# A change to a kernel

A Trainium2 kernel in Tile for eight cores. Each change is traced through the code before it is run; then its result is given, and at the end why.

## The inputs

From the reference program:

~~~python
D_MODEL = 1024
BATCH = 1
SEQ = 256
DEPTH = 1
MIX_WIDTH = D_MODEL
MOBA_HEAD_DIM = 64
MOBA_WIDTH = MIX_WIDTH // 2
MOBA_HEADS = MOBA_WIDTH // MOBA_HEAD_DIM
MOBA_BLOCK = 256
MOBA_TOPK = 3
MOBA_Q_CHUNK = 64
GDN_HEAD_DIM = 128
GDN_WIDTH = MIX_WIDTH - MOBA_WIDTH
GDN_HEADS = GDN_WIDTH // GDN_HEAD_DIM
GDN_CONV = 4
GDN_CHUNK = 64
N_GROUPS = 4
EXPERTS_PER_GROUP = 8
EXPERT_TOPK = 2
EXPERT_FF = D_MODEL // 4
RMS_EPS = 1e-6
IN_SPLITS = (MOBA_WIDTH, MOBA_WIDTH, MOBA_WIDTH, 3 * GDN_WIDTH, GDN_WIDTH, GDN_HEADS, GDN_HEADS)
IN_PROJ_WIDTH = 3 * MOBA_WIDTH + 4 * GDN_WIDTH + 2 * GDN_HEADS
kernel_name = 'hybrid_moba_gdn_hmoe'
_drawn_inputs = setup_float32
def setup_float32(seed: int = 0) -> dict:
    key = jax.random.key(0)
    ks = jax.random.split(key, 16)
    f32 = jnp.float32
    D = D_MODEL
    x = jax.random.normal(ks[0], (BATCH, SEQ, D), f32)
    attn_norm = 1.0 + 0.02 * jax.random.normal(ks[1], (DEPTH, D), f32)
    w_in = jax.random.normal(ks[2], (DEPTH, D, IN_PROJ_WIDTH), f32) * D ** -0.5
    conv_w = jax.random.normal(ks[3], (DEPTH, GDN_CONV, 3 * GDN_WIDTH), f32) * GDN_CONV ** -0.5
    A_log = jnp.log(jax.random.uniform(ks[4], (DEPTH, GDN_HEADS), f32, 1.0, 16.0))
    dt = jnp.exp(jax.random.uniform(ks[5], (DEPTH, GDN_HEADS), f32, np.log(1e-3), np.log(1e-1)))
    dt_bias = dt + jnp.log(-jnp.expm1(-dt))
    gdn_norm = 1.0 + 0.02 * jax.random.normal(ks[6], (DEPTH, GDN_HEAD_DIM), f32)
    w_out = jax.random.normal(ks[7], (DEPTH, MIX_WIDTH, D), f32) * MIX_WIDTH ** -0.5
    ffn_norm = 1.0 + 0.02 * jax.random.normal(ks[8], (DEPTH, D), f32)
    w_group = jax.random.normal(ks[9], (DEPTH, D, N_GROUPS), f32) * D ** -0.5
    w_router = jax.random.normal(ks[10], (DEPTH, D, N_GROUPS * EXPERTS_PER_GROUP), f32) * D ** -0.5
    w_gate = jax.random.normal(ks[11], (DEPTH, N_GROUPS, EXPERTS_PER_GROUP, D, EXPERT_FF), f32) * D ** -0.5
    w_up = jax.random.normal(ks[12], (DEPTH, N_GROUPS, EXPERTS_PER_GROUP, D, EXPERT_FF), f32) * D ** -0.5
    w_down = jax.random.normal(ks[13], (DEPTH, N_GROUPS, EXPERTS_PER_GROUP, EXPERT_FF, D), f32) * EXPERT_FF ** -0.5
    final_norm = 1.0 + 0.02 * jax.random.normal(ks[14], (D,), f32)
    return {'x': x, 'attn_norm': attn_norm, 'w_in': w_in, 'conv_w': conv_w, 'A_log': A_log,
            'dt_bias': dt_bias, 'gdn_norm': gdn_norm, 'w_out': w_out, 'ffn_norm': ffn_norm,
            'w_group': w_group, 'w_router': w_router, 'w_gate': w_gate, 'w_up': w_up,
            'w_down': w_down, 'final_norm': final_norm}
def setup_float32(seed=0):
    import zlib
    import numpy as np
    out = dict(_drawn_inputs(seed))
    spreads = {}
    factors = {'gdn_norm': 3.486, 'final_norm': 8.219, 'ffn_norm': 3.303}
    for name, (base, spread) in spreads.items():
        noise = np.random.default_rng([zlib.crc32(name.encode()), seed]).standard_normal(out[name].shape)
        drawn = base * np.exp(spread * noise) if base else spread * noise
        out[name] = __import__('jax').numpy.asarray(drawn.astype(out[name].dtype))
    for name, factor in factors.items():
        out[name] = (out[name] * factor).astype(out[name].dtype)
    return out
def setup_inputs():
    return {k: jnp.asarray(v).astype(jnp.bfloat16) for k, v in setup_float32(0).items()}
~~~

## The kernel

This version passes the check below. Parts that the changes do not touch are left out, as marked.

~~~python
import ml_dtypes
import numpy as np
import concourse.bass as bass
from concourse import mybir
F32 = mybir.dt.float32
BF = mybir.dt.bfloat16
FH = mybir.dt.float16
OP = mybir.AluOpType
AF = mybir.ActivationFunctionType
AX = mybir.AxisListType
ET = mybir.EngineType
GROUP = [list(range(8))]
NEG = -1.0e30
CAP = 64
EPS = 1e-6
def input_shard_spec():
    return {
        "w_gate": (None, ("core_a", "core_b"), "hbm", None, None),
        "w_up": (None, ("core_a", "core_b"), "hbm", None, None),
        "w_down": (None, ("core_a", "core_b"), "hbm", None, None),
    }
def _const_tables():
# ... lines 23 to 40 left out
def kernel(tc, ins, outs):
# ... lines 42 to 45 left out
    ctab = nc.inline_tensor(carr)
    itab = nc.inline_tensor(np.eye(128).astype(ml_dtypes.bfloat16))
    def mm(o, l, r, start=True, stop=True):
        t.matmul(o, lhsT=l, rhs=r, start=start, stop=stop)
    with tc.sbuf_pool(name="sb", bufs=1) as sb:
        def T(name, shape, dt=F32):
            return sb.tile(shape, dt, name=name)
        id_ = T("id_", [128, 128], BF)
        ident = id_[:]
        x_nat = T("x_nat", [128, 2, 1024], BF)
        ct = T("ct", list(carr.shape), BF)
        vec = T("vec", [28, 128], BF)
        w_k = T("w_k", [128, 8, 128], BF)
        w_q = T("w_q", [128, 8, 128], BF)
        w_v = T("w_v", [128, 8, 128], BF)
        w_n = T("w_n", [128, 8, 136], BF)
        w_m = T("w_m", [128, 8, 128], BF)
        adr = T("adr", [128, 2, 4], BF)
        gnr = T("gnr", [128, 64], BF)
        wr = T("wr", [128, 8, 36], BF)
# ... lines 66 to 76 left out
        cvw = ins["conv_w"][0]
        def wload(eng, dst, off, n):
            eng.dma_start(out=dst, in_=w_in[:, :, bass.ds(off, n)])
        with tc.manual_schedule(engines={ET.SP, ET.Activation, ET.Pool}):
# ... lines 81 to 83 left out
            nc.scalar.dma_start(out=vec[0:8], in_=ins["attn_norm"][0].rearrange("(k p) -> k p", p=128))
# ... lines 85 to 87 left out
            nc.gpsimd.dma_start(out=vec[8:16], in_=ins["ffn_norm"][0].rearrange("(k p) -> k p", p=128))
# ... lines 89 to 95 left out
            nc.scalar.dma_start(out=ct[:], in_=ctab[:, :])
            wload(nc.sync, w_q[:], 1536 + h128, 128)
            wload(nc.sync, w_v[:], 2560 + h128, 128)
            for i in range(3):
                nc.gpsimd.dma_start(out=vec[16 + 4 * i : 20 + 4 * i], in_=cvw[:, bass.ds(512 * i + h128, 128)])
            wload(nc.sync, w_m[:, :, 0:64], pid * 64, 64)
            wload(nc.sync, w_m[:, :, 64:128], 512 + pid * 64, 64)
            nc.gpsimd.dma_start(out=gnr[:], in_=ins["gdn_norm"][0:1, bass.ds(half * 64, 64)].partition_broadcast(128))
# ... lines 104 to 106 left out
            for a in range(2):
                nc.sync.dma_start(out=w_o[64 * a : 64 * a + 64], in_=wov[a][:, :, bass.ds(pid * 128, 128)])
            nc.gpsimd.dma_start(out=wr[:, :, 0:4], in_=ins["w_group"][0].rearrange("(k p) c -> p k c", p=128))
            nc.gpsimd.dma_start(out=wr[:, :, 4:36], in_=ins["w_router"][0].rearrange("(k p) c -> p k c", p=128))
# ... lines 111 to 116 left out
        def C(name, a=0, n=None):
            o, w = coff[name]
            return ct[:, o + a : o + (n if n is not None else w)]
        nhalf = T("nhalf", [128, 2])
# ... lines 121 to 123 left out
        ones = T("ones", [128, 128], BF)
        v.memset(ones[:], 1.0)
        ones32 = T("ones32", [128, 128])
        v.memset(ones32[:], 1.0)
        raws = {}
        for nm in ("gk", "gq", "gv"):
            raws[nm] = T("raw_" + nm, [128, 260])
            v.memset(raws[nm][:, 0:4], 0.0)
        warm = T("warm", [128, 1])
        s.activation(warm[:], ones32[:, 0:1], AF.Tanh)
        def pow_(o, i, e=nhalf):
            g.tensor_tensor(o, i, e[:, 0 : i.shape[1]], OP.pow)
        with tc.psum_pool(name="ps", bufs=8) as ps:
            def P(name, shape=None, dt=F32):
                return ps.tile(shape or [128, 512], dt, name=name, tag="b")
            ssx = T("ssx", [128, 2])
# ... lines 140 to 142 left out
            rx = T("rx", [128, 2])
            v.tensor_scalar(ssx[:], ssx[:], 1.0 / 1024, EPS, OP.mult, OP.add)
            pow_(rx[:], ssx[:])
# ... lines 146 to 149 left out
            xh = T("xh", [128, 8, 256], BF)
# ... lines 151 to 155 left out
            for k in range(8):
# ... lines 157 to 159 left out
            idz = T("idz", [128, 256])
            id32 = idz[:, 0:128]
            v.memset(idz[:, 128:256], 0.0)
            v.tensor_copy(id32, ident)
            dr = T("dr", [128, 2, 128])
            for tt in range(2):
                v.tensor_scalar(dr[:, tt], id32, rx[:, tt : tt + 1], None, OP.mult)
            def projT(name, w):
                p = P(name)
                for i, xx in enumerate((xh, xl)):
                    for k in range(8):
                        mm(p[:, 0:256], w[:, k], xx[:, k], start=i + k == 0, stop=i == 1 and k == 7)
                return p
            pgk = projT("pgk", w_k)
            rbp = P("rbp")
            mm(rbp[:, 0:256], ones32[:], dr[:].rearrange("p a b -> p (a b)"))
            RB = T("RB", [128, 256])
            s.activation(RB[:], rbp[:, 0:256], AF.Copy)
            pvec2 = P("pvec2", [128, 64], BF)
            t.transpose(pvec2[:, 0:28], vec[:], id_[0:28, 0:28])
            vf = T("vf", [128, 20])
            v.tensor_copy(vf[:], pvec2[:, 8:28])
            fnf = vf[:, 0:8]
            cwf = vf[:, 8:20]
            v.tensor_tensor(raws["gk"][:, 4:260], pgk[:, 0:256], RB[:], OP.mult)
# ... lines 185 to 189 left out
            zv = T("zv", [128, 2, 136])
            for tt in range(2):
                s.activation(zv[:, tt], pnat[:, tt * 136 : tt * 136 + 136], AF.Copy, scale=rx[:, tt : tt + 1])
            id16 = T("id16", [128, 128], FH)
            g.tensor_copy(id16[:], ident)
            adf = T("adf", [128, 2, 1])
            v.tensor_copy(adf[:], adr[:, :, bass.ds(head, 1)])
            mA = T("mA", [128, 2])
            eA = T("eA", [128, 1])
            s.activation(eA[:], adf[:, 0], AF.Exp)
            v.tensor_scalar(mA[:], eA[:].to_broadcast([128, 2]), -1.0, None, OP.mult)
            acts = {}
            def conv(i, nm):
                rw = raws[nm]
                c = T("c_" + nm, [128, 256])
                v.tensor_scalar(c[:], rw[:, 1:257], cwf[:, 4 * i : 4 * i + 1], None, OP.mult)
                for j in range(1, 4):
                    v.scalar_tensor_tensor(c[:], rw[:, 1 + j : 257 + j], cwf[:, 4 * i + j : 4 * i + j + 1], c[:], OP.mult, OP.add)
                return c
            def silu2(nm, c):
                th = T("th_" + nm, [128, 256])
                s.activation(th[:], c[:], AF.Tanh, scale=0.5)
                a = T("a_" + nm, [128, 256])
                v.scalar_tensor_tensor(a[:], th[:], 1.0, c[:], OP.add, OP.mult)
                acts[nm] = a
                return a
            ck = conv(1, "gk")
            ks = silu2("gk", ck)
            ab = T("ab", [128, 2, 2])
            for j in range(2):
                v.tensor_copy(ab[:, j].unsqueeze(2), zv[:, :, bass.ds(head + (128 + 4 * j), 1)])
# ... lines 221 to 226 left out
            v.tensor_scalar(gm[:, 0], gm[:, 0], 1.0, None, OP.add)
            dec = T("dec", [128, 2])
            g.tensor_tensor(dec[:], gm[:, 0], mA[:], OP.pow)
            v.tensor_tensor(dec[:], dec[:], gm[:, 1], OP.mult)
            dd = T("dd", [128, 2, 128])
            for tt in range(2):
                v.tensor_scalar(dd[:, tt], id32, dec[:, tt : tt + 1], None, OP.mult)
            tb = T("tb", [128, 2])
            s.activation(tb[:], ab[:, 1], AF.Tanh, scale=0.5)
            bsel = T("bsel", [128, 2])
            v.tensor_scalar(bsel[:], tb[:], 1.0, 0.5, OP.add, OP.mult)
            rg = P("rg")
            mm(rg[:, 0:256], ones32[:], dd[:].rearrange("p a b -> p (a b)"))
            E = T("E", [128, 384])
            v.tensor_tensor_scan(E[:, 0:256], rg[:, 0:256], idz[:], 0.0, OP.mult, OP.add)
            v.tensor_tensor_scan(E[:, 256:384], rg[:, 128:256], id32, 0.0, OP.mult, OP.add)
# ... lines 243 to 245 left out
            ksq = T("ksq", [128, 256])
            s.activation(ksq[:], ks[:], AF.Square)
            for tt in range(2):
                mm(kk[:, 384 + tt : 385 + tt], ksq[:, tt * 128 : tt * 128 + 128], ones32[:, 0:1])
            nk = T("nk", [128, 2])
# ... lines 251 to 254 left out
            Nh = [T(f"Nh{i}", [128, 128], FH) for i in range(2)]
            N = T("N", [128, 384])
            v.scalar_tensor_tensor(N[:, 0:256], kk[:, 0:256], fk[:, 0:1], E[:, 0:256], OP.mult, OP.mult)
            v.scalar_tensor_tensor(N[:, 256:384], kk[:, 256:384], fk[:, 1:2], E[:, 256:384], OP.mult, OP.mult)
            Nd = [N[:, 0:128], N[:, 256:384]]
# ... lines 260 to 265 left out
            PQ = T("PQ", [128, 384])
# ... lines 267 to 269 left out
            st = {}
            def f_q():
                p = projT("pgq", w_q)
                v.tensor_tensor(raws["gq"][:, 4:260], p[:, 0:256], RB[:], OP.mult)
                silu2("gq", conv(0, "gq"))
            def f_v():
                p = projT("pgv", w_v)
                v.tensor_tensor(raws["gv"][:, 4:260], p[:, 0:256], RB[:], OP.mult)
                silu2("gv", conv(2, "gv"))
            def f_nat():
                st["mv"] = zv
                zt = T("zt", [128, 2, 64])
                s.activation(zt[:], zv[:, :, 64:128], AF.Tanh, scale=0.5)
                v.scalar_tensor_tensor(zg[:], zt[:], 1.0, zv[:, :, 64:128], OP.add, OP.mult)
                gnf = T("gnf", [128, 64])
                g.tensor_scalar(gnf[:], gnr[:], 0.5, 0.0, OP.mult, OP.add)
                g.tensor_tensor(zg[:], zg[:], gnf[:].unsqueeze(1).to_broadcast([128, 2, 64]), OP.mult)
            def f_m():
                p = projT("pm", w_m)
                qT = T("qT", [64, 256])
                kT = T("kT", [64, 256])
                v.tensor_tensor(qT[:], p[0:64, 0:256], RB[0:64], OP.mult)
                v.tensor_tensor(kT[:], p[64:128, 0:256], RB[64:128], OP.mult)
                st["q"], st["k"] = qT, kT
            def f_qk():
                qs = acts["gq"]
                p = P("qk")
                mm(p[:, 0:256], ks[:, 0:128], qs[:])
                mm(p[:, 256:384], ks[:, 128:256], qs[:, 128:256])
                qsq = T("qsq", [128, 256])
                s.activation(qsq[:], qs[:], AF.Square)
                for tt in range(2):
                    mm(p[:, 384 + tt : 385 + tt], qsq[:, tt * 128 : tt * 128 + 128], ones32[:, 0:1])
                v.tensor_scalar(eq[:], p[:, 384:386], 128 * EPS / 4, 128 * EPS * EPS, OP.mult, OP.add)
                v.scalar_tensor_tensor(PQ[:, 0:256], p[:, 0:256], fk[:, 0:1], E[:, 0:256], OP.mult, OP.mult)
                v.scalar_tensor_tensor(PQ[:, 256:384], p[:, 256:384], fk[:, 1:2], E[:, 256:384], OP.mult, OP.mult)
            def f_vt():
                vs = acts["gv"]
                p = P("vtp")
                for tt in range(2):
                    t.transpose(p[:, tt * 128 : tt * 128 + 128], vs[:, tt * 128 : tt * 128 + 128], id32)
                    s.activation(vn[:, tt], p[:, tt * 128 : tt * 128 + 128], AF.Copy, scale=sk[:, tt : tt + 1])
            def f_sc():
                qT, kT = st["q"], st["k"]
                sc = P("sc")
                mm(sc[:, 0:128], qT[:, 0:128], kT[:, 0:128], stop=False)
                mm(sc[:, 0:128], ident, C("causal"), start=False)
                mm(sc[:, 128:256], qT[:, 128:256], kT[:, 0:128])
                mm(sc[:, 256:384], qT[:, 128:256], kT[:, 128:256], stop=False)
                mm(sc[:, 256:384], ident, C("causal"), start=False)
                mx = T("mx", [128, 2])
                v.tensor_reduce(mx[:, 0:1], sc[:, 0:128], AX.X, OP.max)
                v.tensor_reduce(mx[:, 1:2], sc[:, 128:384], AX.X, OP.max)
                nmx = T("nmx", [128, 2])
                v.tensor_scalar(nmx[:], mx[:], -0.125, None, OP.mult)
                pe_ = T("pe_", [128, 384])
                rs = T("rs", [128, 2])
                s.activation(pe_[:, 0:128], sc[:, 0:128], AF.Exp, bias=nmx[:, 0:1], scale=0.125, accum_out=rs[:, 0:1])
                s.activation(pe_[:, 128:384], sc[:, 128:384], AF.Exp, bias=nmx[:, 1:2], scale=0.125, accum_out=rs[:, 1:2])
                rr = T("rr", [128, 2])
                v.reciprocal(rr[:], rs[:])
                st["pe"], st["rr"] = pe_, rr
            def f_pt():
                ptp = P("ptp")
                for b in range(3):
                    t.transpose(ptp[:, b * 128 : b * 128 + 128], st["pe"][:, b * 128 : b * 128 + 128], id32)
                pT = T("pT", [128, 384])
                s.activation(pT[:], ptp[:, 0:384], AF.Copy)
                st["pT"] = pT
            def f_pv():
                pT, mv, rr = st["pT"], st["mv"], st["rr"]
                p = P("pam")
                mm(p[:, 0:64], pT[:, 0:128], mv[:, 0, 0:64])
                mm(p[:, 64:128], pT[:, 128:256], mv[:, 0, 0:64], stop=False)
                mm(p[:, 64:128], pT[:, 256:384], mv[:, 1, 0:64], start=False)
                for tt in range(2):
                    v.tensor_scalar(nat[:, tt, 0:64], p[:, tt * 64 : tt * 64 + 64], rr[:, tt : tt + 1], None, OP.mult)
# ... lines 347 to 351 left out
            def f_wc1():
                wrf = T("wrf", [128, 8, 36])
                g.tensor_tensor(wrf[:], wr[:], fnf.unsqueeze(2).to_broadcast([128, 8, 36]), OP.mult)
                g.tensor_copy(wrh[:], wrf[:])
                g.tensor_tensor(wrl[:], wrf[:], wrh[:], OP.subtract)
                g.tensor_copy(wsl[:, 0:1], wrh[:, bass.ds(pid, 1)])
                g.tensor_copy(wsl[:, 1:2], wrl[:, bass.ds(pid, 1)])
                p = P("wrp", [128, 8, 128], BF)
                for k in range(8):
                    t.transpose(p[:, k], w_row[:, k * 128 : k * 128 + 128], ident)
                wrT = T("wrT", [128, 8, 128], BF)
                s.activation(wrT[:], p[:], AF.Copy)
                st["wrT"] = wrT
                p2 = P("xsp", [128, 1024], BF)
                for tt in range(2):
                    t.transpose(p2[:, tt * 128 : tt * 128 + 128], x_sl[:, tt], ident)
                v.tensor_copy(xsT[:], p2[:, 0:256])
            def f_wc2():
                p = P("wcp")
                for i, w in enumerate((wrh, wrl)):
                    for k in range(8):
                        mm(p[:, 0:36], st["wrT"][:, k], w[:, k], start=i + k == 0, stop=i == 1 and k == 7)
                v.tensor_copy(Wc[:], p[:, 0:36])
            fill = [f_q, f_v, f_qk, f_nat, f_vt, f_m, f_sc, f_pt, f_pv, f_wc1, f_wc2]
            def filler(n=1):
                for _ in range(n):
                    if fill:
                        fill.pop(0)()
            def evac(name, p, i, neg=False):
                a = T(f"{name}_{i}", [128, 256], FH)
                if i == 0:
                    if neg:
                        v.tensor_scalar(a[:], p[:, 0:256], -1.0, None, OP.mult)
                    else:
                        v.tensor_copy(a[:], p[:, 0:256])
                else:
                    s.activation(a[:], p[:, 0:256], AF.Copy, scale=-1.0 if neg else 1.0)
                return a[:, 0:128], a[:, 128:256]
            i16 = id16[:]
            N8, N8T, IN8T, N32T, N128T = [None] * 2, [None] * 2, [None] * 2, [None] * 2, [None] * 2
            for i in range(2):
                ntp = P(f"ntp{i}", [128, 128], FH)
                t.transpose(ntp[:, 0:128], Nh[i][:], i16)
# ... lines 395 to 397 left out
                v.tensor_tensor(N8T[i], ntp[:, 0:128], C("m8T"), OP.mult)
                g.tensor_tensor(IN8T[i], i16, N8T[i], OP.subtract)
                v.tensor_tensor(N32T[i], ntp[:, 0:128], C("m32T"), OP.mult)
                v.tensor_tensor(N128T[i], ntp[:, 0:128], C("m128T"), OP.mult)
# ... lines 402 to 407 left out
            filler()
# ... lines 409 to 422 left out
            for lv, NT in (("a", N32T), ("b", N128T)):
                M, Q = [0, 0], [0, 0]
# ... lines 425 to 445 left out
            R, Z = [0, 0], [0, 0]
# ... lines 447 to 462 left out
            while fill:
                filler()
# ... lines 465 to 468 left out
            mm(pu[:, 128:256], N[:, 128:256], u0[:])
            z1 = T("z1", [128, 128])
            v.tensor_tensor(z1[:], vn[:, 1], pu[:, 128:256], OP.subtract)
            po = P("po")
            mm(po[:, 0:128], PQ[:, 0:128], u0[:])
            pu1 = P("pu1")
            mm(pu1[:, 0:128], Z[1][:], z1[:])
            mm(po[:, 128:256], PQ[:, 128:256], u0[:], stop=False)
            u1 = T("u1", [128, 128])
            v.tensor_copy(u1[:], pu1[:, 0:128])
            mm(po[:, 128:256], PQ[:, 256:384], u1[:], start=False)
# ... lines 480 to 483 left out
            for tt in range(2):
                c = slice(tt, tt + 1)
                s.activation(jo[:, tt], po[:, tt * 128 : tt * 128 + 128], AF.Square, accum_out=so[:, c])
                v.tensor_scalar(so[:, c], so[:, c], 1.0 / 128, eq[:, c], OP.mult, OP.add)
                pow_(ro[:, c], so[:, c])
                v.scalar_tensor_tensor(nat[:, tt, 64:128], po[:, bass.ds(half * 64 + tt * 128, 64)], ro[:, c], zg[:, tt], OP.mult, OP.mult)
                t.transpose(pmx[:, tt * 128 : tt * 128 + 128], nat[:, tt], id32)
            mix = T("mix", [128, 256], BF)
            v.tensor_copy(mix[:], pmx[:, 0:256])
            mixf = T("mixf", [128, 256])
# ... lines 494 to 535 left out
            L = T("L", [128, 2, 36])
# ... lines 537 to 553 left out
            mm(pp[:, 4:8], ones[:], mke[:, 0], stop=False)
# ... lines 555 to 558 left out
            G = T("G", [128, 2, 4, CAP], BF)
# ... lines 560 to 570 left out
        with tc.psum_pool(name="pm", bufs=4) as pm, tc.psum_pool(name="py", bufs=1) as py:
            def PM(name, shape=None, dt=F32):
                return pm.tile(shape or [128, 512], dt, name=name, tag="m")
# ... lines 574 to 594 left out
            W = T("W", [128, 2, 4, CAP], BF)
# ... lines 596 to 600 left out
            yp = [[py.tile([128, 512], F32, name=f"yp{a}{b}") for b in range(2)] for a in range(2)]
            hid = T("hid", [128, 4, 2, CAP], BF)
            ye = T("ye", [128, 2, 1024], BF)
            WT = T("WT", [128, 2, 2, 128], BF)
# ... lines 605 to 674 left out
~~~

## The check

Each version is built for the chip and then run in the instruction-level simulator with its race detector on. The run must end, and the outputs must be finite and agree with the reference within bounds. A version can fail by a data race, a semaphore race, a deadlock, NaN or inf, wrong values, a read of memory that it has not written, or a refusal by the build. The simulator fills memory that was never written with NaN and refuses most reads of bytes that still belong to an earlier tile. Tile gives a tile its slot at its first write; tiles of one tag take their slots in the order in which the code first writes them, while other ready work may be reordered; a deadlock over slots is found when the kernel is built.

## Change 1, to the kernel above

~~~diff
--- before.py
+++ after.py
@@ -54,7 +54,7 @@
         ident = id_[:]
         x_nat = T("x_nat", [128, 2, 1024], BF)
         ct = T("ct", list(carr.shape), BF)
-        vec = T("vec", [28, 128], BF)
+        vec = T("vec", [16, 128], BF)
         w_k = T("w_k", [128, 8, 128], BF)
         w_q = T("w_q", [128, 8, 128], BF)
         w_v = T("w_v", [128, 8, 128], BF)
@@ -74,18 +74,19 @@
         w_in = ins["w_in"][0].rearrange("(k p) c -> p k c", p=128)
         wov = ins["w_out"][0].rearrange("(a r p) c -> a p r c", a=2, p=64)
         fnv = ins["final_norm"].rearrange("(q c) -> q c", q=4)
-        cvw = ins["conv_w"][0]
         def wload(eng, dst, off, n):
             eng.dma_start(out=dst, in_=w_in[:, :, bass.ds(off, n)])
+        cvs = T("cvs", [12, 512], BF)
         with tc.manual_schedule(engines={ET.SP, ET.Activation, ET.Pool}):
             nc.sync.dma_start(out=x_nat[:, 0], in_=xv[0])
             nc.scalar.dma_start(out=id_[:], in_=itab[:, :])
             nc.scalar.dma_start(out=x_nat[:, 1], in_=xv[1])
-            nc.scalar.dma_start(out=vec[0:8], in_=ins["attn_norm"][0].rearrange("(k p) -> k p", p=128))
+            nc.sync.dma_start(out=vec[0:8], in_=ins["attn_norm"][0].rearrange("(k p) -> k p", p=128))
             wload(nc.gpsimd, w_n[:, :, 128:136], 3584, 8)
             nc.gpsimd.dma_start(out=adr[:, 0], in_=ins["A_log"][0:1, :].partition_broadcast(128))
             nc.gpsimd.dma_start(out=adr[:, 1], in_=ins["dt_bias"][0:1, :].partition_broadcast(128))
-            nc.gpsimd.dma_start(out=vec[8:16], in_=ins["ffn_norm"][0].rearrange("(k p) -> k p", p=128))
+            for i in range(3):
+                nc.scalar.dma_start(out=cvs[4 * i : 4 * i + 4], in_=ins["conv_w"][0][:, 512 * i : 512 * i + 512])
             pid = nc.partition_id()
             head = pid // 2
             half = pid % 2
@@ -93,21 +94,20 @@
             wload(nc.sync, w_k[:], 2048 + h128, 128)
             wload(nc.sync, w_n[:, :, 64:128], 3072 + pid * 64, 64)
             wload(nc.sync, w_n[:, :, 0:64], 1024 + pid * 64, 64)
-            nc.scalar.dma_start(out=ct[:], in_=ctab[:, :])
             wload(nc.sync, w_q[:], 1536 + h128, 128)
+            nc.sync.dma_start(out=ct[:], in_=ctab[:, :])
             wload(nc.sync, w_v[:], 2560 + h128, 128)
-            for i in range(3):
-                nc.gpsimd.dma_start(out=vec[16 + 4 * i : 20 + 4 * i], in_=cvw[:, bass.ds(512 * i + h128, 128)])
             wload(nc.sync, w_m[:, :, 0:64], pid * 64, 64)
             wload(nc.sync, w_m[:, :, 64:128], 512 + pid * 64, 64)
+            nc.gpsimd.dma_start(out=vec[8:16], in_=ins["ffn_norm"][0].rearrange("(k p) -> k p", p=128))
             nc.gpsimd.dma_start(out=gnr[:], in_=ins["gdn_norm"][0:1, bass.ds(half * 64, 64)].partition_broadcast(128))
             nc.sync.dma_start(out=w_row[0:64], in_=ins["w_out"][0][bass.ds(pid * 64, 64), :])
             nc.sync.dma_start(out=w_row[64:128], in_=ins["w_out"][0][bass.ds(512 + pid * 64, 64), :])
             nc.sync.dma_start(out=x_sl[:], in_=ins["x"][0].rearrange("(t p) d -> p t d", p=128)[:, :, bass.ds(pid * 128, 128)])
+            nc.gpsimd.dma_start(out=wr[:, :, 0:4], in_=ins["w_group"][0].rearrange("(k p) c -> p k c", p=128))
+            nc.gpsimd.dma_start(out=wr[:, :, 4:36], in_=ins["w_router"][0].rearrange("(k p) c -> p k c", p=128))
             for a in range(2):
                 nc.sync.dma_start(out=w_o[64 * a : 64 * a + 64], in_=wov[a][:, :, bass.ds(pid * 128, 128)])
-            nc.gpsimd.dma_start(out=wr[:, :, 0:4], in_=ins["w_group"][0].rearrange("(k p) c -> p k c", p=128))
-            nc.gpsimd.dma_start(out=wr[:, :, 4:36], in_=ins["w_router"][0].rearrange("(k p) c -> p k c", p=128))
             for e in range(4):
                 nc.sync.dma_start(out=wg[:, e], in_=ins["w_gate"][0, 0, e].rearrange("(k p) f -> p k f", p=128))
                 nc.sync.dma_start(out=wu[:, e], in_=ins["w_up"][0, 0, e].rearrange("(k p) f -> p k f", p=128))
@@ -117,146 +117,166 @@
         def C(name, a=0, n=None):
             o, w = coff[name]
             return ct[:, o + a : o + (n if n is not None else w)]
+        ones = T("ones", [128, 512], BF)
+        v.memset(ones[:], 1.0)
+        ones32 = T("ones32", [128, 128])
+        v.memset(ones32[:], 1.0)
         nhalf = T("nhalf", [128, 2])
         v.memset(nhalf[:], -0.5)
         phalf = T("phalf", [128, 2])
         v.memset(phalf[:], 0.5)
-        ones = T("ones", [128, 128], BF)
-        v.memset(ones[:], 1.0)
-        ones32 = T("ones32", [128, 128])
-        v.memset(ones32[:], 1.0)
         raws = {}
         for nm in ("gk", "gq", "gv"):
             raws[nm] = T("raw_" + nm, [128, 260])
             v.memset(raws[nm][:, 0:4], 0.0)
+        idz = T("idz", [128, 256])
+        id32 = idz[:, 0:128]
+        v.memset(idz[:, 128:256], 0.0)
         warm = T("warm", [128, 1])
         s.activation(warm[:], ones32[:, 0:1], AF.Tanh)
         def pow_(o, i, e=nhalf):
             g.tensor_tensor(o, i, e[:, 0 : i.shape[1]], OP.pow)
-        with tc.psum_pool(name="ps", bufs=8) as ps:
+        psA = tc.psum_pool(name="ps", bufs=8)
+        with psA as ps, tc.manual_schedule(engines={ET.PE, ET.Activation, ET.DVE, ET.Pool}):
             def P(name, shape=None, dt=F32):
                 return ps.tile(shape or [128, 512], dt, name=name, tag="b")
+            def warmup(n, name):
+                p = P(name)
+                for _ in range(n):
+                    mm(p[:], ones[:, 0:128], ones[:])
+            warmup(6, "wu0")
+            v.tensor_copy(id32, ident)
             ssx = T("ssx", [128, 2])
             junk = T("junk", [128, 2, 1024], BF)
             s.activation(junk[:, 0], x_nat[:, 0], AF.Square, accum_out=ssx[:, 0:1])
             v.scalar_tensor_tensor(junk[:, 1], x_nat[:, 1], 1.0, x_nat[:, 1], OP.mult, OP.mult, accum_out=ssx[:, 1:2])
-            rx = T("rx", [128, 2])
-            v.tensor_scalar(ssx[:], ssx[:], 1.0 / 1024, EPS, OP.mult, OP.add)
-            pow_(rx[:], ssx[:])
             pvec = P("pvec", [128, 64], BF)
             t.transpose(pvec[:, 0:8], vec[0:8], id_[0:8, 0:8])
             anf = T("anf", [128, 8])
             v.tensor_copy(anf[:], pvec[:, 0:8])
+            v.tensor_scalar(ssx[:], ssx[:], 1.0 / 1024, EPS, OP.mult, OP.add)
+            rx = T("rx", [128, 2])
+            pow_(rx[:], ssx[:])
+            id16 = T("id16", [128, 128], FH)
+            g.tensor_copy(id16[:], ident)
             xh = T("xh", [128, 8, 256], BF)
             xl = T("xl", [128, 8, 256], BF)
             xTp = [P(f"xTp{i}", [128, 2, 256], BF) for i in range(4)]
             for k in range(8):
                 for tt in range(2):
                     t.transpose(xTp[k // 2][:, k % 2, tt * 128 : tt * 128 + 128], x_nat[:, tt, k * 128 : k * 128 + 128], ident)
+            dr = T("dr", [128, 2, 128])
             for k in range(8):
                 s.activation(xh[:, k], xTp[k // 2][:, k % 2], AF.Copy, scale=anf[:, k : k + 1])
             for k in range(8):
                 v.scalar_tensor_tensor(xl[:, k], xTp[k // 2][:, k % 2], anf[:, k : k + 1], xh[:, k], OP.mult, OP.subtract)
-            idz = T("idz", [128, 256])
-            id32 = idz[:, 0:128]
-            v.memset(idz[:, 128:256], 0.0)
-            v.tensor_copy(id32, ident)
-            dr = T("dr", [128, 2, 128])
-            for tt in range(2):
-                v.tensor_scalar(dr[:, tt], id32, rx[:, tt : tt + 1], None, OP.mult)
-            def projT(name, w):
-                p = P(name)
-                for i, xx in enumerate((xh, xl)):
-                    for k in range(8):
-                        mm(p[:, 0:256], w[:, k], xx[:, k], start=i + k == 0, stop=i == 1 and k == 7)
-                return p
-            pgk = projT("pgk", w_k)
+                if k == 4:
+                    for tt in range(2):
+                        v.tensor_scalar(dr[:, tt], id32, rx[:, tt : tt + 1], None, OP.mult)
+            def projT(p, w, xx, i, ks_=range(8)):
+                for k in ks_:
+                    mm(p[:, 0:256], w[:, k], xx[:, k], start=i + k == 0, stop=i == 1 and k == 7)
+            RB = T("RB", [128, 256])
+            pgk = P("pgk")
+            projT(pgk, w_k, xh, 0)
             rbp = P("rbp")
             mm(rbp[:, 0:256], ones32[:], dr[:].rearrange("p a b -> p (a b)"))
-            RB = T("RB", [128, 256])
             s.activation(RB[:], rbp[:, 0:256], AF.Copy)
+            projT(pgk, w_k, xl, 1)
+            v.tensor_tensor(raws["gk"][:, 4:260], pgk[:, 0:256], RB[:], OP.mult)
+            cv = T("cv", [12, 128], BF)
+            v.tensor_copy(cv[:], cvs[:, bass.ds(h128, 128)])
             pvec2 = P("pvec2", [128, 64], BF)
-            t.transpose(pvec2[:, 0:28], vec[:], id_[0:28, 0:28])
-            vf = T("vf", [128, 20])
-            v.tensor_copy(vf[:], pvec2[:, 8:28])
-            fnf = vf[:, 0:8]
-            cwf = vf[:, 8:20]
-            v.tensor_tensor(raws["gk"][:, 4:260], pgk[:, 0:256], RB[:], OP.mult)
+            t.transpose(pvec2[:, 0:12], cv[:], id_[0:12, 0:12])
+            t.transpose(pvec2[:, 12:28], vec[:], id_[0:16, 0:16])
+            vf = T("vf", [128, 28])
+            v.tensor_copy(vf[:], pvec2[:, 0:28])
+            cwf = vf[:, 0:12]
+            fnf = vf[:, 20:28]
+            adf = T("adf", [128, 2, 1])
+            g.tensor_copy(adf[:], adr[:, :, bass.ds(head, 1)])
+            eA = T("eA", [128, 1])
+            s.activation(eA[:], adf[:, 0], AF.Exp)
+            mA = T("mA", [128, 2])
+            g.tensor_scalar(mA[:], eA[:].to_broadcast([128, 2]), -1.0, 0.0, OP.mult, OP.add)
+            acts = {}
+            def tap(e, nm, i, j):
+                rw = raws[nm]
+                c = T("c_" + nm, [128, 256]) if j == 0 else acts["c" + nm]
+                acts["c" + nm] = c
+                w = cwf[:, 4 * i + j : 4 * i + j + 1]
+                if j == 0:
+                    if e is v:
+                        e.tensor_scalar(c[:], rw[:, 1:257], w, None, OP.mult)
+                    else:
+                        s.activation(c[:], rw[:, 1:257], AF.Copy, scale=w)
+                else:
+                    e.scalar_tensor_tensor(c[:], rw[:, 1 + j : 257 + j], w, c[:], OP.mult, OP.add)
+            def silu2(e, nm):
+                c = acts["c" + nm]
+                th = T("th_" + nm, [128, 256])
+                s.activation(th[:], c[:], AF.Tanh, scale=0.5)
+                a = T("a_" + nm, [128, 256])
+                e.scalar_tensor_tensor(a[:], th[:], 1.0, c[:], OP.add, OP.mult)
+                acts[nm] = a
+                return a
+            for j in range(4):
+                tap(v, "gk", 1, j)
             pnat = P("pnat")
             for tt in range(2):
                 for i, xx in enumerate((xh, xl)):
                     for k in range(8):
                         mm(pnat[:, tt * 136 : tt * 136 + 136], xx[:, k, tt * 128 : tt * 128 + 128], w_n[:, k], start=i + k == 0, stop=i == 1 and k == 7)
-            zv = T("zv", [128, 2, 136])
-            for tt in range(2):
-                s.activation(zv[:, tt], pnat[:, tt * 136 : tt * 136 + 136], AF.Copy, scale=rx[:, tt : tt + 1])
-            id16 = T("id16", [128, 128], FH)
-            g.tensor_copy(id16[:], ident)
-            adf = T("adf", [128, 2, 1])
-            v.tensor_copy(adf[:], adr[:, :, bass.ds(head, 1)])
-            mA = T("mA", [128, 2])
-            eA = T("eA", [128, 1])
-            s.activation(eA[:], adf[:, 0], AF.Exp)
-            v.tensor_scalar(mA[:], eA[:].to_broadcast([128, 2]), -1.0, None, OP.mult)
-            acts = {}
-            def conv(i, nm):
-                rw = raws[nm]
-                c = T("c_" + nm, [128, 256])
-                v.tensor_scalar(c[:], rw[:, 1:257], cwf[:, 4 * i : 4 * i + 1], None, OP.mult)
-                for j in range(1, 4):
-                    v.scalar_tensor_tensor(c[:], rw[:, 1 + j : 257 + j], cwf[:, 4 * i + j : 4 * i + j + 1], c[:], OP.mult, OP.add)
-                return c
-            def silu2(nm, c):
-                th = T("th_" + nm, [128, 256])
-                s.activation(th[:], c[:], AF.Tanh, scale=0.5)
-                a = T("a_" + nm, [128, 256])
-                v.scalar_tensor_tensor(a[:], th[:], 1.0, c[:], OP.add, OP.mult)
-                acts[nm] = a
-                return a
-            ck = conv(1, "gk")
-            ks = silu2("gk", ck)
+            pgq = P("pgq")
+            projT(pgq, w_q, xh, 0)
+            projT(pgq, w_q, xl, 1)
+            ks = silu2(v, "gk")
             ab = T("ab", [128, 2, 2])
+            pn2 = pnat[:, 0:272].rearrange("p (t c) -> p t c", t=2)
             for j in range(2):
-                v.tensor_copy(ab[:, j].unsqueeze(2), zv[:, :, bass.ds(head + (128 + 4 * j), 1)])
+                v.tensor_tensor(ab[:, j].unsqueeze(2), pn2[:, :, bass.ds(head + (128 + 4 * j), 1)], rx[:].unsqueeze(2), OP.mult)
             ga = T("ga", [128, 2])
             v.tensor_scalar(ga[:], ab[:, 0], adf[:, 1], None, OP.add)
             gm = T("gm", [128, 2, 2])
             v.scalar_tensor_tensor(gm[:, 0], ga[:], -1.0, ga[:], OP.mult, OP.min)
             v.scalar_tensor_tensor(gm[:, 1], ga[:], 0.0, mA[:], OP.max, OP.mult)
             s.activation(gm[:], gm[:], AF.Exp)
-            v.tensor_scalar(gm[:, 0], gm[:, 0], 1.0, None, OP.add)
             dec = T("dec", [128, 2])
-            g.tensor_tensor(dec[:], gm[:, 0], mA[:], OP.pow)
-            v.tensor_tensor(dec[:], dec[:], gm[:, 1], OP.mult)
-            dd = T("dd", [128, 2, 128])
-            for tt in range(2):
-                v.tensor_scalar(dd[:, tt], id32, dec[:, tt : tt + 1], None, OP.mult)
+            g.tensor_scalar(dec[:], gm[:, 0], 1.0, 0.0, OP.add, OP.add)
+            g.tensor_tensor(dec[:], dec[:], mA[:], OP.pow)
             tb = T("tb", [128, 2])
             s.activation(tb[:], ab[:, 1], AF.Tanh, scale=0.5)
+            ksq = T("ksq", [128, 256])
+            s.activation(ksq[:], ks[:], AF.Square)
             bsel = T("bsel", [128, 2])
             v.tensor_scalar(bsel[:], tb[:], 1.0, 0.5, OP.add, OP.mult)
-            rg = P("rg")
-            mm(rg[:, 0:256], ones32[:], dd[:].rearrange("p a b -> p (a b)"))
-            E = T("E", [128, 384])
-            v.tensor_tensor_scan(E[:, 0:256], rg[:, 0:256], idz[:], 0.0, OP.mult, OP.add)
-            v.tensor_tensor_scan(E[:, 256:384], rg[:, 128:256], id32, 0.0, OP.mult, OP.add)
+            zv = T("zv", [128, 2, 128])
+            for tt in range(2):
+                s.activation(zv[:, tt], pnat[:, tt * 136 : tt * 136 + 128], AF.Copy, scale=rx[:, tt : tt + 1])
+            dd = T("dd", [128, 2, 128])
+            for tt in range(2):
+                v.tensor_scalar(dd[:, tt], id32, dec[:, tt : tt + 1], gm[:, 1, tt : tt + 1], OP.mult, OP.mult)
+            v.tensor_tensor(raws["gq"][:, 4:260], pgq[:, 0:256], RB[:], OP.mult)
             kk = P("kk")
             mm(kk[:, 0:256], ks[:, 0:128], ks[:])
             mm(kk[:, 256:384], ks[:, 128:256], ks[:, 128:256])
-            ksq = T("ksq", [128, 256])
-            s.activation(ksq[:], ks[:], AF.Square)
             for tt in range(2):
                 mm(kk[:, 384 + tt : 385 + tt], ksq[:, tt * 128 : tt * 128 + 128], ones32[:, 0:1])
+            rg = P("rg")
+            mm(rg[:, 0:256], ones32[:], dd[:].rearrange("p a b -> p (a b)"))
             nk = T("nk", [128, 2])
             v.tensor_scalar(nk[:], kk[:, 384:386], 4 * EPS, None, OP.add)
             fk = T("fk", [128, 2])
             v.reciprocal(fk[:], nk[:])
             v.tensor_tensor(fk[:], bsel[:], fk[:], OP.mult)
+            E = T("E", [128, 384])
+            v.tensor_tensor_scan(E[:, 0:256], rg[:, 0:256], idz[:], 0.0, OP.mult, OP.add)
+            v.tensor_tensor_scan(E[:, 256:384], rg[:, 128:256], id32, 0.0, OP.mult, OP.add)
             Nh = [T(f"Nh{i}", [128, 128], FH) for i in range(2)]
             N = T("N", [128, 384])
+            Nd = [N[:, 0:128], N[:, 256:384]]
             v.scalar_tensor_tensor(N[:, 0:256], kk[:, 0:256], fk[:, 0:1], E[:, 0:256], OP.mult, OP.mult)
             v.scalar_tensor_tensor(N[:, 256:384], kk[:, 256:384], fk[:, 1:2], E[:, 256:384], OP.mult, OP.mult)
-            Nd = [N[:, 0:128], N[:, 256:384]]
             for i in range(2):
                 v.tensor_tensor(Nh[i][:], Nd[i], C("upper_s"), OP.mult)
             sk = T("sk", [128, 2])
@@ -267,39 +287,56 @@
             eq = T("eq", [128, 2])
             nat = T("nat", [128, 2, 128])
             zg = T("zg", [128, 2, 64])
-            st = {}
-            def f_q():
-                p = projT("pgq", w_q)
-                v.tensor_tensor(raws["gq"][:, 4:260], p[:, 0:256], RB[:], OP.mult)
-                silu2("gq", conv(0, "gq"))
-            def f_v():
-                p = projT("pgv", w_v)
-                v.tensor_tensor(raws["gv"][:, 4:260], p[:, 0:256], RB[:], OP.mult)
-                silu2("gv", conv(2, "gv"))
-            def f_nat():
-                st["mv"] = zv
+            qT = T("qT", [64, 256])
+            kT = T("kT", [64, 256])
+            st = {"mv": zv}
+            def fp(nm, w, i, ks_):
+                def f():
+                    if i == 0 and ks_[0] == 0:
+                        st[nm] = P("p" + nm)
+                    projT(st[nm], w, (xh, xl)[i], i, ks_)
+                return f
+            def f_q1():
+                tap(g, "gq", 0, 0)
+                tap(g, "gq", 0, 1)
+            def f_q2():
+                tap(g, "gq", 0, 2)
+                tap(g, "gq", 0, 3)
+            def f_q3():
+                silu2(g, "gq")
+                qsq = T("qsq", [128, 256])
+                s.activation(qsq[:], acts["gq"][:], AF.Square)
+                st["qsq"] = qsq
+            def f_v0():
+                v.tensor_tensor(raws["gv"][:, 4:260], st["gv"][:, 0:256], RB[:], OP.mult)
+                tap(g, "gv", 2, 0)
+                tap(g, "gv", 2, 1)
+            def f_v1():
+                tap(g, "gv", 2, 2)
+                tap(g, "gv", 2, 3)
+            def f_v2():
+                silu2(g, "gv")
+            def f_z1():
                 zt = T("zt", [128, 2, 64])
                 s.activation(zt[:], zv[:, :, 64:128], AF.Tanh, scale=0.5)
-                v.scalar_tensor_tensor(zg[:], zt[:], 1.0, zv[:, :, 64:128], OP.add, OP.mult)
                 gnf = T("gnf", [128, 64])
                 g.tensor_scalar(gnf[:], gnr[:], 0.5, 0.0, OP.mult, OP.add)
+                g.scalar_tensor_tensor(zg[:], zt[:], 1.0, zv[:, :, 64:128], OP.add, OP.mult)
                 g.tensor_tensor(zg[:], zg[:], gnf[:].unsqueeze(1).to_broadcast([128, 2, 64]), OP.mult)
             def f_m():
-                p = projT("pm", w_m)
-                qT = T("qT", [64, 256])
-                kT = T("kT", [64, 256])
+                p = st["m"]
                 v.tensor_tensor(qT[:], p[0:64, 0:256], RB[0:64], OP.mult)
                 v.tensor_tensor(kT[:], p[64:128, 0:256], RB[64:128], OP.mult)
-                st["q"], st["k"] = qT, kT
             def f_qk():
                 qs = acts["gq"]
                 p = P("qk")
                 mm(p[:, 0:256], ks[:, 0:128], qs[:])
                 mm(p[:, 256:384], ks[:, 128:256], qs[:, 128:256])
-                qsq = T("qsq", [128, 256])
-                s.activation(qsq[:], qs[:], AF.Square)
                 for tt in range(2):
-                    mm(p[:, 384 + tt : 385 + tt], qsq[:, tt * 128 : tt * 128 + 128], ones32[:, 0:1])
+                    mm(p[:, 384 + tt : 385 + tt], st["qsq"][:, tt * 128 : tt * 128 + 128], ones32[:, 0:1])
+                st["qk"] = p
+            def f_qk2():
+                p = st["qk"]
                 v.tensor_scalar(eq[:], p[:, 384:386], 128 * EPS / 4, 128 * EPS * EPS, OP.mult, OP.add)
                 v.scalar_tensor_tensor(PQ[:, 0:256], p[:, 0:256], fk[:, 0:1], E[:, 0:256], OP.mult, OP.mult)
                 v.scalar_tensor_tensor(PQ[:, 256:384], p[:, 256:384], fk[:, 1:2], E[:, 256:384], OP.mult, OP.mult)
@@ -308,15 +345,18 @@
                 p = P("vtp")
                 for tt in range(2):
                     t.transpose(p[:, tt * 128 : tt * 128 + 128], vs[:, tt * 128 : tt * 128 + 128], id32)
+                for tt in range(2):
                     s.activation(vn[:, tt], p[:, tt * 128 : tt * 128 + 128], AF.Copy, scale=sk[:, tt : tt + 1])
             def f_sc():
-                qT, kT = st["q"], st["k"]
                 sc = P("sc")
                 mm(sc[:, 0:128], qT[:, 0:128], kT[:, 0:128], stop=False)
                 mm(sc[:, 0:128], ident, C("causal"), start=False)
                 mm(sc[:, 128:256], qT[:, 128:256], kT[:, 0:128])
                 mm(sc[:, 256:384], qT[:, 128:256], kT[:, 128:256], stop=False)
                 mm(sc[:, 256:384], ident, C("causal"), start=False)
+                st["sc"] = sc
+            def f_sc2():
+                sc = st["sc"]
                 mx = T("mx", [128, 2])
                 v.tensor_reduce(mx[:, 0:1], sc[:, 0:128], AX.X, OP.max)
                 v.tensor_reduce(mx[:, 1:2], sc[:, 128:384], AX.X, OP.max)
@@ -327,8 +367,7 @@
                 s.activation(pe_[:, 0:128], sc[:, 0:128], AF.Exp, bias=nmx[:, 0:1], scale=0.125, accum_out=rs[:, 0:1])
                 s.activation(pe_[:, 128:384], sc[:, 128:384], AF.Exp, bias=nmx[:, 1:2], scale=0.125, accum_out=rs[:, 1:2])
                 rr = T("rr", [128, 2])
-                v.reciprocal(rr[:], rs[:])
-                st["pe"], st["rr"] = pe_, rr
+                st["pe"], st["rr"], st["rs"] = pe_, rr, rs
             def f_pt():
                 ptp = P("ptp")
                 for b in range(3):
@@ -336,6 +375,7 @@
                 pT = T("pT", [128, 384])
                 s.activation(pT[:], ptp[:, 0:384], AF.Copy)
                 st["pT"] = pT
+                v.reciprocal(st["rr"][:], st["rs"][:])
             def f_pv():
                 pT, mv, rr = st["pT"], st["mv"], st["rr"]
                 p = P("pam")
@@ -349,34 +389,52 @@
             Wc = T("Wc", [128, 36])
             xsT = T("xsT", [128, 256], BF)
             wsl = T("wsl", [128, 2, 36], BF)
-            def f_wc1():
+            def f_wc0():
                 wrf = T("wrf", [128, 8, 36])
                 g.tensor_tensor(wrf[:], wr[:], fnf.unsqueeze(2).to_broadcast([128, 8, 36]), OP.mult)
                 g.tensor_copy(wrh[:], wrf[:])
                 g.tensor_tensor(wrl[:], wrf[:], wrh[:], OP.subtract)
                 g.tensor_copy(wsl[:, 0:1], wrh[:, bass.ds(pid, 1)])
                 g.tensor_copy(wsl[:, 1:2], wrl[:, bass.ds(pid, 1)])
+            def f_wc1():
                 p = P("wrp", [128, 8, 128], BF)
                 for k in range(8):
                     t.transpose(p[:, k], w_row[:, k * 128 : k * 128 + 128], ident)
                 wrT = T("wrT", [128, 8, 128], BF)
                 s.activation(wrT[:], p[:], AF.Copy)
                 st["wrT"] = wrT
+            def f_wc2():
                 p2 = P("xsp", [128, 1024], BF)
                 for tt in range(2):
                     t.transpose(p2[:, tt * 128 : tt * 128 + 128], x_sl[:, tt], ident)
                 v.tensor_copy(xsT[:], p2[:, 0:256])
-            def f_wc2():
                 p = P("wcp")
                 for i, w in enumerate((wrh, wrl)):
                     for k in range(8):
                         mm(p[:, 0:36], st["wrT"][:, k], w[:, k], start=i + k == 0, stop=i == 1 and k == 7)
                 v.tensor_copy(Wc[:], p[:, 0:36])
-            fill = [f_q, f_v, f_qk, f_nat, f_vt, f_m, f_sc, f_pt, f_pv, f_wc1, f_wc2]
-            def filler(n=1):
-                for _ in range(n):
-                    if fill:
-                        fill.pop(0)()
+            R4 = [range(0, 4), range(4, 8)]
+            fill = [
+                [f_q1, fp("gv", w_v, 0, R4[0])],
+                [f_q2, fp("gv", w_v, 0, R4[1])],
+                [f_q3, fp("gv", w_v, 1, R4[0])],
+                [fp("gv", w_v, 1, R4[1]), f_v0],
+                [f_qk, f_v1],
+                [f_qk2, f_v2, fp("m", w_m, 0, R4[0])],
+                [fp("m", w_m, 0, R4[1]), f_z1],
+                [fp("m", w_m, 1, R4[0]), f_wc0],
+                [fp("m", w_m, 1, R4[1]), f_m],
+                [f_vt],
+                [f_sc],
+                [f_sc2],
+                [f_wc1],
+                [f_pt],
+                [f_wc2, f_pv],
+            ]
+            def filler():
+                if fill:
+                    for f in fill.pop(0):
+                        f()
             def evac(name, p, i, neg=False):
                 a = T(f"{name}_{i}", [128, 256], FH)
                 if i == 0:
@@ -389,22 +447,25 @@
                 return a[:, 0:128], a[:, 128:256]
             i16 = id16[:]
             N8, N8T, IN8T, N32T, N128T = [None] * 2, [None] * 2, [None] * 2, [None] * 2, [None] * 2
+            ntp = []
             for i in range(2):
-                ntp = P(f"ntp{i}", [128, 128], FH)
-                t.transpose(ntp[:, 0:128], Nh[i][:], i16)
+                ntp.append(P(f"ntp{i}", [128, 128], FH))
+                t.transpose(ntp[i][:, 0:128], Nh[i][:], i16)
                 tl = T(f"ns{i}", [128, 5, 128], FH)
                 N8[i], N8T[i], IN8T[i], N32T[i], N128T[i] = (tl[:, j] for j in range(5))
                 v.tensor_tensor(N8[i], Nh[i][:], C("m8"), OP.mult)
-                v.tensor_tensor(N8T[i], ntp[:, 0:128], C("m8T"), OP.mult)
-                g.tensor_tensor(IN8T[i], i16, N8T[i], OP.subtract)
-                v.tensor_tensor(N32T[i], ntp[:, 0:128], C("m32T"), OP.mult)
-                v.tensor_tensor(N128T[i], ntp[:, 0:128], C("m128T"), OP.mult)
+                v.tensor_tensor(N8T[i], ntp[i][:, 0:128], C("m8T"), OP.mult)
+                v.tensor_tensor(IN8T[i], i16, N8T[i], OP.subtract)
+            filler()
             S, Pt, X = [0, 0], [0, 0], [0, 0]
             for i in range(2):
                 p = P(f"pa{i}")
                 mm(p[:, 0:128], N8T[i], N8[i])
                 mm(p[:, 128:256], N8[i], N8T[i])
                 S[i] = evac("S2", p, i)
+            for i in range(2):
+                v.tensor_tensor(N32T[i], ntp[i][:, 0:128], C("m32T"), OP.mult)
+                v.tensor_tensor(N128T[i], ntp[i][:, 0:128], C("m128T"), OP.mult)
             filler()
             for i in range(2):
                 p = P(f"pb{i}")
@@ -460,37 +521,43 @@
                 mm(p[:, 0:128], R[i][:], X[i][0])
                 Z[i] = T(f"Z{i}", [128, 128])
                 v.tensor_tensor(Z[i][:], X[i][0], p[:, 0:128], OP.add)
-            while fill:
-                filler()
+            filler()
             pu = P("pu")
             mm(pu[:, 0:128], Z[0][:], vn[:, 0])
             u0 = T("u0", [128, 128])
             v.tensor_copy(u0[:], pu[:, 0:128])
+            filler()
             mm(pu[:, 128:256], N[:, 128:256], u0[:])
             z1 = T("z1", [128, 128])
             v.tensor_tensor(z1[:], vn[:, 1], pu[:, 128:256], OP.subtract)
-            po = P("po")
-            mm(po[:, 0:128], PQ[:, 0:128], u0[:])
+            po = [P(f"po{i}") for i in range(2)]
+            mm(po[0][:, 0:128], PQ[:, 0:128], u0[:])
+            mm(po[1][:, 0:128], PQ[:, 128:256], u0[:], stop=False)
+            filler()
             pu1 = P("pu1")
             mm(pu1[:, 0:128], Z[1][:], z1[:])
-            mm(po[:, 128:256], PQ[:, 128:256], u0[:], stop=False)
             u1 = T("u1", [128, 128])
             v.tensor_copy(u1[:], pu1[:, 0:128])
-            mm(po[:, 128:256], PQ[:, 256:384], u1[:], start=False)
             so = T("so", [128, 2])
             ro = T("ro", [128, 2])
             jo = T("jo", [128, 2, 128])
             pmx = P("pmx")
-            for tt in range(2):
+            while fill:
+                filler()
+            def onorm(tt):
                 c = slice(tt, tt + 1)
-                s.activation(jo[:, tt], po[:, tt * 128 : tt * 128 + 128], AF.Square, accum_out=so[:, c])
+                s.activation(jo[:, tt], po[tt][:, 0:128], AF.Square, accum_out=so[:, c])
                 v.tensor_scalar(so[:, c], so[:, c], 1.0 / 128, eq[:, c], OP.mult, OP.add)
                 pow_(ro[:, c], so[:, c])
-                v.scalar_tensor_tensor(nat[:, tt, 64:128], po[:, bass.ds(half * 64 + tt * 128, 64)], ro[:, c], zg[:, tt], OP.mult, OP.mult)
+                v.scalar_tensor_tensor(nat[:, tt, 64:128], po[tt][:, bass.ds(half * 64, 64)], ro[:, c], zg[:, tt], OP.mult, OP.mult)
+            onorm(0)
+            mm(po[1][:, 0:128], PQ[:, 256:384], u1[:], start=False)
+            onorm(1)
+            mix = T("mix", [128, 256], BF)
+            mixf = T("mixf", [128, 256])
+            for tt in range(2):
                 t.transpose(pmx[:, tt * 128 : tt * 128 + 128], nat[:, tt], id32)
-            mix = T("mix", [128, 256], BF)
             v.tensor_copy(mix[:], pmx[:, 0:256])
-            mixf = T("mixf", [128, 256])
             s.activation(mixf[:], pmx[:, 0:256], AF.Copy)
             pl = P("pl")
             for tt in range(2):
@@ -551,7 +618,7 @@
             v.tensor_tensor(mke[:], Lf[:, :, bass.ds(pid * 4, 4)], top[:, :, 1:2].to_broadcast([128, 2, 4]), OP.is_ge)
             pp = P("pp")
             mm(pp[:, 0:4], C("upper_s"), mke[:, 0])
-            mm(pp[:, 4:8], ones[:], mke[:, 0], stop=False)
+            mm(pp[:, 4:8], ones[:, 0:128], mke[:, 0], stop=False)
             mm(pp[:, 4:8], C("upper_s"), mke[:, 1], start=False)
             pos = T("pos", [128, 2, 4])
             v.scalar_tensor_tensor(pos[:].rearrange("p a b -> p (a b)"), pp[:, 0:8], 1.0, mke[:].rearrange("p a b -> p (a b)"), OP.add, OP.mult)
~~~

### Trace

1. The diff, in its order.
 - Loads: `vec` shrinks to [16,128]; new `cvs` [12,512] holds all conv weights; `ct`, `vec[0:8]`, `ffn_norm` and `wr` loads move between queues or positions.
 - Constants: `ones` becomes [128,512]; `idz` and its zero half move up.
 - PSUM pool "ps", tag "b", 8 slots: its body goes under `manual_schedule` for PE, Activation, DVE and Pool; new tile `wu0`.
 - Front part: `dr`, `RB`, `pvec2`, `vf`, `adf`, `mA` and `pgq` reordered; `cv` is new; `tap` replaces `conv`; `ab` is read from `pnat`; `zv` loses 8 columns; `dd` takes two scalars.
 - `fill` becomes 15 groups; `projT` for gv and m is cut into parts.
 - `ntp` tiles live longer; `IN8T` moves to DVE.
 - Tail: one `filler()` replaces the drain before `pu`; `po` becomes two tiles; `onorm`; `pp` uses `ones[:, 0:128]`.

2. Do the conv weights keep their columns? `cvs[4*i : 4*i+4]` takes `conv_w[0][:, 512*i : 512*i+512]`, so row 4i+j is tap j of stream i. For i=0, 1, 2 the rows are 0–3, 4–7, 8–11, all 12 written. `cv` takes columns `bass.ds(h128, 128)`, the same channels that the old DMA took. The transpose puts `cv` in columns 0–11 and `vec` in 12–27. `cwf = vf[:, 0:12]` fits. `ffn_norm`, rows 8–15 of `vec`, lands in columns 20–27, which is `fnf = vf[:, 20:28]`. The second bf16 transpose starts at byte 24 and has 16 elements, so it is made of aligned pairs; the Trainium skill (PSUM page) says that such pairs land at their own addresses.

3. Is `wu0` a hazard? Six matmuls of 512 fp32 columns fill one 2 KiB bank exactly, each with start=True, from `ones`, which `v.memset(ones[:], 1.0)` has filled. Nothing reads the tile, so it blocks nothing after its last write.

4. New early reads. `id32` is copied from `ident` after `id_` is loaded. `dr` is made inside the `xl` loop at k=4, after `pow_(rx[:], ssx[:])` in the code. The `rbp` matmul sits between the two halves of `pgk`; it has its own tile, so its start flag clears another bank. `pgk` starts at i+k=0 and ends at i=1, k=7. `raws["gk"]` is multiplied after both halves and after `RB`.

5. `ab` from PSUM: `pn2[:, :, bass.ds(...)]` is [128,2,1], `rx[:].unsqueeze(2)` is [128,2,1], and there is one PSUM input. Columns 128–135 hold the same eight gate columns, and the factor rx was formerly applied in `zv`. Remaining printed readers of `zv` use 0:64 and 64:128, inside its 128 columns.

6. The decay: formerly (1+gm0)^mA on Pool, then times gm1 on DVE, then `dd`. Now Pool forms 1+gm0 and the power, and `dd` multiplies id32 by `dec` and `gm[:, 1, tt]`. The product is the same, and both pointer scalars have the same dtype, fp32, as the Vector page asks.

7. Pool operands: the taps, `silu2(g, ...)` and `zg` use `scalar_tensor_tensor` on Pool with `raws`, `c`, `th`, `vf`, `zt` and `zv`, all SBUF. The rule that GpSimd cannot reach PSUM is kept, because `f_v0` leaves the PSUM read to `v`. Tap 0 on Pool's path is an ACTIVATE Copy with a [128,1] scale. Whether Pool has the three-input form is not stated by the Trainium skill; nothing printed speaks against it.

8. Can fixed order on four engines make a cycle? A data dependency points forward in the code, and each engine follows the code, so only slots can close a ring. A ring needs eight tiles whose last accesses lie after a new first write.
 - Up to `rbp` eight tiles have been named: wu0, pvec, xTp0–3, pgk, rbp. `pvec2` is ninth; wu0, pvec and all xTp have had their last access by then.
 - `pnat` and `pgq`: pnat ends at `zv`, pgq at `raws["gq"]`, both ahead of `kk`.
 - Middle: ntp0, ntp1, gv, then pa0, evacuated in the same pass. gv ends in group 4; qk spans groups 5–6; m spans 6–9; sc spans 11–12. About five are held.
 - Tail: pu, po0, po1 and pu1, plus a filler's wrp or ptp, and in the drain xsp, wcp and pam. `pmx` is first written after the drain.
 The count in the printed code stays below eight.

9. Group order in `fill`. gv: four calls give i=0 k 0–3, 4–7, then i=1 k 0–3, 4–7; the tile is made only in the first. `f_v0` follows the last. `f_q3` (group 3) writes `acts["gq"]` and `qsq` before `f_qk` (5). `f_v2` (6) precedes `f_vt` (10). m is complete in group 9 before `f_m`. `f_sc`, `f_sc2`, `f_pt`, `f_pv` are in 11, 12, 14, 15. `f_wc0` (8) and `f_wc1` (13) precede `f_wc2` (15). `rr` is written in `f_pt`, read in `f_pv`.

10. Does `vn` exist when `mm(pu[:, 0:128], Z[0][:], vn[:, 0])` reads it? The old `while fill` guaranteed it; now ten groups must have been popped. Printed calls before `pu` are three: after `IN8T`, after `N128T`, and the one before `pu`. Others may lie in lines 409–422, in the body run twice for `lv`, and in 447–462, which are left out. Seven are needed there; the two-trip body makes that attainable, yet no printed line settles it. This is the weakest place. `PQ` needs only six groups.

11. Split `po`. po[1] opens with start=True, stop=False from `PQ[:, 128:256]`, and closes with start=False from `u1`. It has its own bank, so the fillers between cannot clear its bits. `onorm(0)` reads po[0] while PE adds into po[1], a different bank. `zg` and `eq` are ready, since `while fill` comes before `onorm`. Both halves of `nat` are written before the transposes: 0:64 in `f_pv`, 64:128 in `onorm`.

12. `N32T` and `N128T` are now read from `ntp` after `S`, ahead of the `lv` loop that uses them. `ones[:, 0:128]` restores the stationary shape in `pp`. `idz` is wholly written before the scans. SBUF grows by little (768, 1024 and 256 bytes, less the smaller zv); no sum can be formed.

13. Weighing. The printed lines show no certain fault: layouts, groups and slots agree. The riskiest new access is `vn[:, 0]` at `pu`, which group 10, `[f_vt]`, should write if the left-out fillers are as many as the new spacing implies. A shortfall there would first appear as a read of unwritten memory, the runner-up; a refused Pool operation comes next. The expectation is a pass.

Verdict before the run: it passes the check (chance of passing: 74 in 100).

### Result

The version was refused by the build.

~~~text
ValueError: I-424: Engine Pool is invalid for TensorScalarPtr instruction. Must be DVE. A scalar_tensor_tensor runs only on the Vector engine (DVE), and the compiler refuses the program. Use nc.vector.scalar_tensor_tensor
~~~

## Trying a fix

The message says that `scalar_tensor_tensor`, the TensorScalarPtr instruction, is refused on Pool and must run on DVE. The change set this off in three printed lines. In `tap`, `e.scalar_tensor_tensor` gets `e` = `g` for j = 1 to 3 of gq and gv, so six instructions. In `silu2`, `silu2(g, "gq")` and `silu2(g, "gv")` make two more. `f_z1` calls `g.scalar_tensor_tensor` for `zg`. Step 7 listed these uses but found nothing against them. A repair can issue all nine on `v`, as the earlier kernel did. Mending the two shared bodies and the `zg` line does so without touching the groups of `fill`, and tap 0 of gq and gv keeps its ACTIVATE. The remaining printed Pool operations are two-tensor operations, copies, or `tensor_scalar` with immediates, a form that the passing kernel has in `gnf`.

~~~diff
--- before.py
+++ after.py
@@ -212,5 +212,5 @@
                         s.activation(c[:], rw[:, 1:257], AF.Copy, scale=w)
                 else:
-                    e.scalar_tensor_tensor(c[:], rw[:, 1 + j : 257 + j], w, c[:], OP.mult, OP.add)
+                    v.scalar_tensor_tensor(c[:], rw[:, 1 + j : 257 + j], w, c[:], OP.mult, OP.add)
             def silu2(e, nm):
                 c = acts["c" + nm]
@@ -218,5 +218,5 @@
                 s.activation(th[:], c[:], AF.Tanh, scale=0.5)
                 a = T("a_" + nm, [128, 256])
-                e.scalar_tensor_tensor(a[:], th[:], 1.0, c[:], OP.add, OP.mult)
+                v.scalar_tensor_tensor(a[:], th[:], 1.0, c[:], OP.add, OP.mult)
                 acts[nm] = a
                 return a
@@ -322,5 +322,5 @@
                 gnf = T("gnf", [128, 64])
                 g.tensor_scalar(gnf[:], gnr[:], 0.5, 0.0, OP.mult, OP.add)
-                g.scalar_tensor_tensor(zg[:], zt[:], 1.0, zv[:, :, 64:128], OP.add, OP.mult)
+                v.scalar_tensor_tensor(zg[:], zt[:], 1.0, zv[:, :, 64:128], OP.add, OP.mult)
                 g.tensor_tensor(zg[:], zg[:], gnf[:].unsqueeze(1).to_broadcast([128, 2, 64]), OP.mult)
             def f_m():
~~~

All nine refused instructions now go to DVE with unchanged operands and arithmetic. Their inputs are produced earlier in the code, so the fixed order of DVE gains no backward dependency, and no PSUM or SBUF tile is added. What the refusal may have hidden remains: the left-out `filler()` calls must reach `f_vt` before `pu` reads `vn`, and the left-out lines must keep the slot count within eight. Those are likely sound, so a pass is favoured. Chance of passing: 77 in 100.

The patched version passed the check.

The run confirms that the build takes the nine instructions on DVE and that no second fault was hidden: the fillers reach `f_vt` in time and the slots suffice. The patch cures the fault in all three printed places, though no hunk was run alone and the patched version was not run on a chip. It gives up the move of these nine to Pool; the rest of the change stays. The forecast's "likely sound" was a guess at left-out lines.

## Why change 1 failed

The deciding rule comes from the build's message: this instruction kind is legal on one engine alone, whatever the memory and shapes of its operands. Before the change `conv`, `silu2` and the `zg` line named `v` directly, so no engine parameter could carry the instruction elsewhere. The message names no line; by the order of the code the likely first is `tap(g, "gq", 0, 1)` in `f_q1`.

On a chip. The build refuses this version, so no program exists and nothing reaches a chip.

The trace in hindsight. Step 7 went wrong. It reached the right lines, checked only that the operands lie in SBUF, and closed on "nothing printed speaks against it", an absence used as permission. Yet the printed code gave a warning. In the kernel before the change every printed `scalar_tensor_tensor` is on `v`, and the printed compute calls on `g` are only `tensor_tensor`, `tensor_scalar` and `tensor_copy`. In `tap` itself the `j == 0` case avoids Pool by `s.activation(c[:], rw[:, 1:257], AF.Copy, scale=w)`. The instruction was thus new on that engine and needed its own legality check. Step 13 then ranked it behind the shortage of fillers.

Step 10's worry about `vn[:, 0]` is not borne out: the patched version leaves the filler order and the `pu` line alone, and it passes. Recounted, the eight tiles up to `rbp`, the group numbers and the three byte figures of step 12 agree with the code. Step 12's list is not complete: `vf` grows from 20 to 28 fp32 columns, 32 bytes more per partition, which had no part in the failure.

To carry over. When a change moves an instruction to another engine, check that this engine accepts that instruction kind at all, apart from its operands' memory and shapes; a `scalar_tensor_tensor` is accepted on DVE only, so a `g.` or a helper parameter bound to `g` in front of it is refused.
